# A change to a kernel

A Trainium2 kernel in Tile for eight cores. Each change is traced through the code before it is run; then its result is given, and at the end why.

## The inputs

From the reference program:

~~~python
D_MODEL = 1024
BATCH = 1
SEQ = 2048
DEPTH = 1
GRID_W = 64
CTX_LEN = 256
EPS = 1e-6
HGRN_HEADS = 4
HGRN_DK = 128
HGRN_DV = 128
HGRN_W = HGRN_HEADS * HGRN_DK
HGRN_VW = HGRN_HEADS * HGRN_DV
HGRN_CHUNK = 64
SGU_HEADS = 4
SGU_HEAD_DIM = 128
SGU_W = SGU_HEADS * SGU_HEAD_DIM
SGU_CHUNK = 128
ROWS_PER_CHUNK = SGU_CHUNK // GRID_W
MIX_W = HGRN_VW + SGU_W
IN_W = 3 * HGRN_W + 2 * HGRN_VW + 2 * SGU_W
SPLIT_POINTS = (HGRN_W, 2 * HGRN_W, 3 * HGRN_W, 3 * HGRN_W + HGRN_VW,
                3 * HGRN_W + 2 * HGRN_VW, 3 * HGRN_W + 2 * HGRN_VW + SGU_W)
N_GROUPS = 4
EXPERTS_PER_GROUP = 8
N_EXPERTS = N_GROUPS * EXPERTS_PER_GROUP
TOP_K = 2
D_EXPERT = 512
MOE_BLOCK = 128
kernel_name = 'hybrid_hgrn2_sgu_hmoe_dit'
_first_inputs = setup_float32
_narrow_inputs = setup_float32
~~~

The reference program's inputs, by name, type and shape, before any split over the cores:

~~~text
x: bfloat16 [1, 2048, 1024]
c: bfloat16 [1, 1024]
ctx: bfloat16 [1, 256, 1024]
c_ctx: bfloat16 [1024]
norm1: bfloat16 [1, 1024]
norm2: bfloat16 [1, 1024]
w_mod: bfloat16 [1, 1024, 6144]
b_mod: bfloat16 [1, 6144]
w_in: bfloat16 [1, 1024, 3584]
lb_logits: bfloat16 [1, 2, 512]
hgrn_norm: bfloat16 [1, 512]
sgu_norm: bfloat16 [1, 512]
sgu_w: bfloat16 [1, 4, 128, 128]
sgu_b: bfloat16 [1, 4, 128]
w_out: bfloat16 [1, 1024, 1024]
w_group: bfloat16 [1, 1024, 4]
b_group: bfloat16 [1, 4]
w_router: bfloat16 [1, 1024, 32]
b_router: bfloat16 [1, 32]
w_gate: bfloat16 [1, 32, 1024, 512]
w_up: bfloat16 [1, 32, 1024, 512]
w_down: bfloat16 [1, 32, 512, 1024]
final_norm: bfloat16 [1024]
~~~

## The kernel

This version passes the check below. Parts that the changes do not touch are left out, as marked.

~~~python
import numpy as np
import ml_dtypes
import concourse.bass as bass
import concourse.tile as tile
from concourse import mybir
from concourse.kernels.custom_comms.mesh import tile_mesh_allgather_device, tile_mesh_alltoall_device
BF = mybir.dt.bfloat16
F32 = mybir.dt.float32
I32 = mybir.dt.int32
U32 = mybir.dt.uint32
U16 = mybir.dt.uint16
ALU = mybir.AluOpType
ACT = mybir.ActivationFunctionType
RG = [list(range(8))]
EPS = 1e-6
ALL = ("core_a", "core_b", "hbm")
def input_shard_spec():
    return {
        "x": (None, ALL, None),
        "w_mod": (None, None, ALL),
        "w_gate": (None, None, None, None),
    }
def _consts():
    n = 256
    t = np.arange(n)[:, None]
    i = np.arange(n)[None, :]
    ch_t, ch_i = t // 64, i // 64
    A = ((ch_t == ch_i) & (t <= i)).astype(np.float32) - ((ch_t == ch_i) & (t % 64 <= 31)).astype(np.float32)
    lim = np.where(ch_i < 3, 64 * (ch_i + 1) + 31, 255)
    KT = ((t > i) & (t <= lim)).astype(np.float32)
    r = [64 * m + 31 for m in range(4)]
    G = np.stack([(np.arange(n) <= r[m]) for m in range(4)], 1).astype(np.float32)
    tt = np.arange(n)
    D = np.stack([(tt > r[0]) & (tt <= r[1]), (tt > r[1]) & (tt <= r[2]), (tt > r[2]) & (tt <= r[3]),
                  (tt > r[3])][1:] + [np.ones(n, bool)], 1).astype(np.float32)
    flip2 = lambda m: m[::-1, ::-1]
    Ab, KTb = flip2(A), flip2(KT)
    Gb = G[::-1, ::-1]
    Db = D[::-1]
    cols = {}
    parts = []
    off = 0
    def add(name, a):
        nonlocal off
        a = np.asarray(a, np.float32)
        assert a.shape[0] == 128
        cols[name] = (off, a.shape[1])
        off += a.shape[1]
        parts.append(a)
    add("I", np.eye(128))
    add("AA0", np.concatenate([A[:128, :128], -A[:128, :128]], 1))
    add("AA1", np.concatenate([Ab[:128, :128], -Ab[:128, :128]], 1))
    for d, K in ((0, KT), (1, KTb)):
        for a in range(2):
            for b in range(2):
                add(f"KT{d}{a}{b}", K[a * 128:(a + 1) * 128, b * 128:(b + 1) * 128])
    for d, (g, dd) in ((0, (G, D)), (1, (Gb, Db))):
        z = np.concatenate([g, dd], 1)
        for a in range(2):
            add(f"C{d}{a}", z[a * 128:(a + 1) * 128])
    p = np.arange(128)
    add("LT", (p[:, None] < p[None, :]))
    add("GT", (p[:, None] > p[None, :]))
    add("ONE", np.ones((128, 128)))
    same = (p[:, None] // 64) == (p[None, :] // 64)
    add("M0", same & (p[:, None] <= p[None, :]))
    add("M1", same & (p[:, None] >= p[None, :]))
    add("IOTA", np.broadcast_to(p[None, :], (128, 128)))
    add("RT", np.broadcast_to(np.arange(16)[None, :, None], (128, 16, 16)).reshape(128, 256))
    add("GID", np.broadcast_to((np.arange(32) // 8)[None], (128, 32)))
    add("RST", np.broadcast_to((np.arange(64) % 16 != 0)[None], (128, 64)))
    add("GOFF", np.broadcast_to((np.arange(64) // 16 * 512)[None], (128, 64)))
    add("P", p[:, None])
    return cols, np.concatenate(parts, 1).astype(ml_dtypes.bfloat16)
def kernel(tc, ins, outs):
    nc = tc.nc
    cols, cnp = _consts()
    cdram = nc.inline_tensor(cnp, name="ctab")
    ptab = nc.inline_tensor((np.arange(128)[:, None] + np.array([0, 128])[None]).astype(np.int32), name="ptab")
    out = outs[0][0]
    pid = nc.sync.partition_id()
    x, ctx = ins["x"][0], ins["ctx"][0]
    w_in = ins["w_in"][0].rearrange("(k p) f -> p k f", p=128)
    w_mod = ins["w_mod"][0].rearrange("(k p) f -> p k f", p=128)
    w_out = ins["w_out"][0].rearrange("(k p) f -> p k f", p=128)
    V, S, G_, T = nc.vector, nc.scalar, nc.gpsimd, nc.tensor
    H = nc.dram_tensor("h2_all", [2048, 1024], BF)
    YS = nc.dram_tensor("y_send", [2048, 1024], BF)
    YR = nc.dram_tensor("y_recv", [2048, 1024], BF)
    with tc.sbuf_pool(name="base", bufs=1) as base, tc.psum_pool(name="psum", bufs=8) as psp, \
            tc.sbuf_pool(name="wts", bufs=11) as wp:
        def ps(dt=F32):
            return psp.tile([128, 512 if dt == F32 else 1024], dt, name="bank", tag="bank")
        def chunk(k):
            return wp.tile([128, k, 4096 // k], BF, name="wchunk", tag="wchunk")
        cb = base.tile([128, cnp.shape[1]], BF, name="cb")
        def C(name, lo=0, n=None):
            o, w = cols[name]
            return cb[:, o + lo:o + (w if n is None else lo + n)]
        x_sb = base.tile([128, 2, 1024], BF, name="x_sb")
        ptb = base.tile([128, 2], I32, name="ptb")
        epst = base.tile([128, 1], F32, name="epst")
        V.memset(epst[:], EPS)
        small = lambda shape, dt, name: base.tile(shape, dt, name=name)
        from contextlib import ExitStack
        late_stack = ExitStack()
        with tc.sbuf_pool(name="pa", bufs=1) as pa:
            zs = ExitStack()
            pz = zs.enter_context(tc.sbuf_pool(name="pz", bufs=1))
            rows = pa.tile([128, 128], BF, name="rows")
            ctx_sb = pz.tile([128, 2, 1024], BF, name="ctx_sb")
            wm = [chunk(4), chunk(4)]
            wcx = pz.tile([128, 8, 320], BF, name="wcx")
            V.memset(rows[:], 0.0)
            r8 = lambda a: a.rearrange("(k p) -> k p", p=128)
            nc.sync.dma_start(out=rows[0:8, :], in_=r8(ins["c"][0]))
            nc.sync.dma_start(out=rows[8:16, :], in_=r8(ins["c_ctx"][:]))
            nc.sync.dma_start(out=cb[:], in_=cdram[:, :])
            nc.scalar.dma_start(out=rows[16:24, :], in_=r8(ins["norm1"][0]))
            nc.scalar.dma_start(out=rows[24:32, :], in_=r8(ins["norm2"][0]))
            nc.scalar.dma_start(out=rows[32:40, :], in_=r8(ins["final_norm"][:]))
            nc.scalar.dma_start(out=rows[40:44, :], in_=r8(ins["hgrn_norm"][0]))
            nc.scalar.dma_start(out=rows[44:48, :], in_=r8(ins["sgu_norm"][0]))
            nc.scalar.dma_start(out=rows[48:96, :], in_=r8(ins["b_mod"][0]))
            for k in range(0, 8, 2):
                nc.sync.dma_start(out=wm[k // 4][:, k % 4:k % 4 + 2, 0:768], in_=w_mod[:, k:k + 2])
            nc.sync.dma_start(out=x_sb[:], in_=x.rearrange("(a p) f -> p a f", p=128))
            nc.sync.dma_start(out=ptb[:], in_=ptab[:, :])
            rT = ps(BF)
            T.transpose(rT[:, 0:128], rows[:], C("I"))
            vec = pa.tile([128, 96], F32, name="vec")
            V.tensor_copy(vec[:], rT[:, 0:96])
            sg = pa.tile([128, 16], F32, name="sg")
            S.activation(sg[:], vec[:, 0:16], ACT.Tanh, scale=0.5)
            sil = pa.tile([128, 2, 8], BF, name="sil")
            silt = pa.tile([128, 16], F32, name="silt")
            V.scalar_tensor_tensor(silt[:], sg[:], 1.0, vec[:, 0:16], ALU.add, ALU.mult)
            V.tensor_scalar(sil[:].rearrange("p a b -> p (a b)"), silt[:], 0.5, None, ALU.mult)
            mps = ps()
            for j in range(6):
                for k in range(8):
                    T.matmul(mps[:, 2 * j:2 * j + 2], wm[k // 4][:, k % 4, j * 128:(j + 1) * 128], sil[:, :, k],
                             start=(k == 0), stop=(k == 7))
            mloc = pa.tile([128, 12], F32, name="mloc")
            V.tensor_copy(mloc[:], mps[:, 0:12])
            mall = pa.tile([128, 8, 12], F32, name="mall")
            tile_mesh_allgather_device(tc, mall[:], mloc[:], "R p f -> S p R f", replica_groups=RG)
            mod = pa.tile([128, 2, 48], F32, name="mod")
            for a in range(2):
                V.tensor_tensor(mod[:, a].rearrange("p (r j) -> p r j", r=8),
                                mall[:].rearrange("p r (j a) -> p a r j", a=2)[:, a],
                                vec[:, 48:96].rearrange("p (r j) -> p r j", r=8), ALU.add)
            h1T = pa.tile([128, 8, 256], BF, name="h1T")
            hcT = pz.tile([128, 8, 256], BF, name="hcT")
            A1 = pa.tile([128, 2, 8], F32, name="A1")
            for a in range(2):
                V.scalar_tensor_tensor(A1[:, a], mod[:, a, 8:16], 1.0, vec[:, 16:24], ALU.add, ALU.mult)
            nc.sync.dma_start(out=ctx_sb[:], in_=ctx.rearrange("(a p) f -> p a f", p=128))
            hh = nc.sync.snap(pid // 2)
            eh = nc.sync.snap(pid % 2)
            nc.sync.dma_start(out=wcx[:, :, 0:128], in_=w_in[:, :, bass.ds(512 + hh * 128, 128)])
            nc.sync.dma_start(out=wcx[:, :, 128:256], in_=w_in[:, :, bass.ds(1024 + hh * 128, 128)])
            nc.sync.dma_start(out=wcx[:, :, 256:320], in_=w_in[:, :, bass.ds(1536 + hh * 128 + eh * 64, 64)])
            W = {}
            for nm, c0 in (("zf", 512), ("zb", 1024), ("i", 1536), ("q", 0), ("v", 3072), ("g", 2048), ("u", 2560)):
                W[nm] = chunk(8)
                nc.sync.dma_start(out=W[nm][:], in_=w_in[:, :, c0:c0 + 512])
            wsg = pa.tile([128, 4, 128], BF, name="wsg")
            nc.sync.dma_start(out=wsg[:], in_=ins["sgu_w"][0].rearrange("h i j -> i h j"))
            bsg = pa.tile([128, 4, 128], BF, name="bsg")
            nc.sync.dma_start(out=bsg[:], in_=ins["sgu_b"][0].partition_broadcast(128))
            wo = []
            for n in range(2):
                w = chunk(8)
                nc.sync.dma_start(out=w[:], in_=w_out[:, :, n * 512:(n + 1) * 512])
                wo.append(w)
            wr = base.tile([128, 8, 36], BF, name="wr")
            nc.sync.dma_start(out=wr[:, :, 0:4], in_=ins["w_group"][0].rearrange("(k p) f -> p k f", p=128))
            nc.sync.dma_start(out=wr[:, :, 4:36], in_=ins["w_router"][0].rearrange("(k p) f -> p k f", p=128))
            brow = base.tile([1, 36], BF, name="brow")
            nc.sync.dma_start(out=brow[:, 0:4], in_=ins["b_group"][:, :])
            nc.sync.dma_start(out=brow[:, 4:36], in_=ins["b_router"][:, :])
            def rms(src, ncol, tag):
                ssq = pa.tile([128, 1], F32, name="ssq" + tag)
                junk = pa.tile([128, 1024], BF, name="junk", tag="junk", bufs=1)
                S.activation(junk[:, 0:ncol], src, ACT.Square, accum_out=ssq[:])
                lnv = pa.tile([128, 1], F32, name="lnv" + tag)
                S.activation(lnv[:], ssq[:], ACT.Ln, scale=1.0 / ncol, bias=epst[:])
                r = pa.tile([128, 1], F32, name="rst" + tag)
                S.activation(r[:], lnv[:], ACT.Exp, scale=-0.5)
                return r
            for nm, src, dst, a in (("x", x_sb, h1T, 0), ("c", ctx_sb, hcT, 1)):
                xn = pz.tile([128, 2, 1024], BF, name="xn", tag="xn", bufs=2)
                for t in range(2):
                    r = rms(src[:, t], 1024, f"n1{nm}{t}")
                    V.tensor_scalar(xn[:, t], src[:, t], r[:], None, ALU.mult)
                for k2 in range(2):
                    tp = ps(BF)
                    for kk in range(4):
                        for t in range(2):
                            T.transpose(tp[:, kk * 256 + t * 128: kk * 256 + (t + 1) * 128],
                                        xn[:, t, (k2 * 4 + kk) * 128:(k2 * 4 + kk + 1) * 128], C("I"))
                    for kk in range(4):
                        k = k2 * 4 + kk
                        V.tensor_scalar(dst[:, k], tp[:, kk * 256:(kk + 1) * 256], A1[:, a, k:k + 1],
                                        mod[:, a, k:k + 1], ALU.mult, ALU.add)
            def log_gates(zps, lf, lk, n):
                ab = pz.tile([128, 512], F32, name="ab", tag="ab", bufs=2)
                S.activation(ab[:, 0:n], zps, ACT.Abs)
                ex = pz.tile([128, 512], F32, name="ex", tag="ex", bufs=2)
                S.activation(ex[:, 0:n], ab[:, 0:n], ACT.Exp, scale=-1.0)
                ln = pz.tile([128, 512], F32, name="ln", tag="ln", bufs=2)
                S.activation(ln[:, 0:n], ex[:, 0:n], ACT.Ln, bias=1.0)
                V.scalar_tensor_tensor(lf, zps, 0.0, ln[:, 0:n], ALU.min, ALU.subtract)
                V.tensor_tensor(lk, lf, zps, ALU.subtract)
            lf = pz.tile([128, 2, 2, 512], BF, name="lf")
            lk = pz.tile([128, 2, 2, 512], BF, name="lk")
            for d in range(2):
                for t in range(2):
                    z = ps()
                    for k in range(8):
                        T.matmul(z[:], h1T[:, k, t * 128:(t + 1) * 128], W["zf" if d == 0 else "zb"][:, k],
                                 start=(k == 0), stop=(k == 7))
                    log_gates(z[:], lf[:, d, t], lk[:, d, t], 512)
            vt = pa.tile([128, 2, 512], BF, name="vt")
            vz = pz.tile([128, 2, 4, 2, 128], BF, name="vz")
            G_.memset(vz[:].rearrange("p a b c d -> p (a b c d)"), 0.0)
            for t in range(2):
                z = ps()
                for k in range(8):
                    T.matmul(z[:], h1T[:, k, t * 128:(t + 1) * 128], W["i"][:, k], start=(k == 0), stop=(k == 7))
                S.copy(vt[:, t], z[:])
                for hf in range(2):
                    sl = slice(hf * 64, hf * 64 + 64)
                    V.tensor_copy(vz[sl, t, :, hf, :], vt[sl, t].rearrange("p (h e) -> p h e", h=4))
            lfc = pz.tile([128, 2, 256], BF, name="lfc")
            lkc = pz.tile([128, 2, 256], BF, name="lkc")
            ic = pz.tile([128, 2, 64], BF, name="ic")
            for t in range(2):
                z = ps()
                for k in range(8):
                    T.matmul(z[:, 0:320], hcT[:, k, t * 128:(t + 1) * 128], wcx[:, k], start=(k == 0), stop=(k == 7))
                log_gates(z[:, 0:256], lfc[:, t], lkc[:, t], 256)
                V.tensor_copy(ic[:, t], z[:, 256:320])
            ktc = pz.tile([128, 2, 256], BF, name="ktc")
# ... lines 246 to 260 left out
            st = pz.tile([128, 2, 8, 64], F32, name="st")
# ... lines 262 to 271 left out
            gx = pa.tile([128, 2, 4, 8], F32, name="gx")
            S.activation(gx[:].rearrange("p a b c -> p (a b c)"), gp[:, 0:64], ACT.Exp)
            kt = pz.tile([128, 2, 2, 512], BF, name="kt")
# ... lines 275 to 282 left out
            spt = pa.tile([128, 2, 4, 3, 128], BF, name="spt")
            snd = pz.tile([128, 8, 2, 66], BF, name="snd")
# ... lines 285 to 302 left out
            rcv = pz.tile([128, 8, 2, 66], BF, name="rcv")
# ... lines 304 to 310 left out
            snd2 = pz.tile([128, 8, 2, 64], BF, name="snd2")
            V.tensor_copy(snd2[:].rearrange("p r d e -> p d r e"), st[:])
            rcv2 = pa.tile([128, 2, 8, 64], BF, name="rcv2")
            tile_mesh_alltoall_device(tc, rcv2[:], snd2[:], "R P S d e -> S P d R e", replica_groups=RG)
            qT = pa.tile([128, 4, 256], BF, name="qT")
# ... lines 316 to 323 left out
            E = pa.tile([128, 2, 4, 2, 2, 128], BF, name="E")
            qd = pa.tile([128, 2, 4, 256], BF, name="qd")
            qc = pa.tile([128, 2, 4, 256], BF, name="qc")
# ... lines 327 to 343 left out
            sc = pa.tile([128, 2, 2, 4, 128], BF, name="sc")
            zrow = pz.tile([1, 128], BF, name="zrow")
            V.memset(zrow[:], 0.0)
            for d in range(2):
                for t in range(2):
                    sp_ = ps()
                    T.matmul(sp_[:], zrow[:], zrow[:, 0:1].to_broadcast([1, 512]), start=True, stop=False, skip_group_check=True)
                    for h in range(4):
                        for a in range(4):
# ... lines 353 to 355 left out
                            T.matmul(sp_[32 * a:32 * a + 32, h * 128 + c0:h * 128 + c0 + n],
                                     E[:, d, h, t, 1, 32 * a:32 * a + 32],
                                     qd[:, d, h, t * 128 + c0:t * 128 + c0 + n],
                                     start=False, stop=(h == 3 and a == 3), skip_group_check=True,
                                     tile_position=(0, 32 * a))
                    V.tensor_tensor(sc[:, d, t], sp_[:].rearrange("p (a b) -> p a b", a=4),
                                    C(f"M{d}").unsqueeze(1).to_broadcast([128, 4, 128]), ALU.mult)
            zs.close()
            ls = ExitStack()
            pl = ls.enter_context(tc.sbuf_pool(name="pl", bufs=1, reuse_waits="tile"))
            pr = late_stack.enter_context(tc.sbuf_pool(name="pr", bufs=1, side="right", reuse_waits="tile"))
            zt = pl.tile([128, 1024], BF, name="zt")
            V.memset(zt[:], 0.0)
            nc.sync.dma_start(out=YS[:, :].rearrange("(a p) f -> p a f", p=128), in_=zt[:].unsqueeze(1).to_broadcast([128, 16, 1024]))
            x2 = pr.tile([128, 2, 1024], F32, name="x2")
            bc = pr.tile([128, 5, 1024], BF, name="bc")
            h2 = pr.tile([128, 2, 1024], BF, name="h2")
            wst = pl.tile([128, 4, 128], BF, name="wst")
            tp = ps(BF)
            for h in range(4):
                T.transpose(tp[:, h * 128:(h + 1) * 128], wsg[:, h], C("I"))
            V.tensor_copy(wst[:].rearrange("p a b -> p (a b)"), tp[:, 0:512])
            vn = pl.tile([128, 2, 512], BF, name="vn")
            gv = pl.tile([128, 2, 512], BF, name="gv")
            for t in range(2):
                z = ps()
                for k in range(8):
                    T.matmul(z[:], h1T[:, k, t * 128:(t + 1) * 128], W["v"][:, k], start=(k == 0), stop=(k == 7))
                S.activation(gv[:, t], z[:], ACT.Gelu_apprx_tanh)
            gu = pl.tile([128, 4, 256], BF, name="gu")
            sgl = pa.tile([128, 4, 256], BF, name="sgl")
            hgain = pa.tile([128, 4], F32, name="hgain")
            V.tensor_scalar(hgain[:], vec[:, 40:44], 0.5, None, ALU.mult)
            for nm in ("g", "u"):
                for h2_ in range(2):
                    qp = ps()
                    for hh_ in range(2):
                        h = h2_ * 2 + hh_
                        for k in range(8):
                            T.matmul(qp[:, hh_ * 256:(hh_ + 1) * 256], W[nm][:, k, h * 128:(h + 1) * 128], h1T[:, k],
                                     start=(k == 0), stop=(k == 7))
                    if nm == "u":
                        S.activation(gu[:, h2_ * 2:h2_ * 2 + 2].rearrange("p a b -> p (a b)"), qp[:], ACT.Gelu_apprx_tanh)
                    else:
                        th = pl.tile([128, 512], BF, name="th", tag="th", bufs=2)
                        S.activation(th[:], qp[:], ACT.Tanh, scale=0.5)
                        tg = pl.tile([128, 512], BF, name="tg", tag="tg", bufs=2)
                        V.scalar_tensor_tensor(tg[:], th[:], 1.0, qp[:], ALU.add, ALU.mult)
                        for hh_ in range(2):
                            h = h2_ * 2 + hh_
                            V.tensor_scalar(sgl[:, h], tg[:, hh_ * 256:(hh_ + 1) * 256], hgain[:, h:h + 1], None, ALU.mult)
            mixT = pl.tile([128, 8, 256], BF, name="mixT")
            for t in range(2):
                r = rms(gv[:, t], 512, f"sg{t}")
                V.tensor_scalar(vn[:, t], gv[:, t], r[:], None, ALU.mult)
                mp = ps()
                for h in range(4):
                    T.matmul(mp[:, h * 128:(h + 1) * 128], vn[:, t, h * 128:(h + 1) * 128], wst[:, h], start=True, stop=True)
                for h in range(4):
                    mx = pl.tile([128, 128], BF, name="mx", tag="mx", bufs=4)
                    V.scalar_tensor_tensor(mx[:], mp[:, h * 128:(h + 1) * 128], vec[:, 44 + h:45 + h], bsg[:, h],
                                           ALU.mult, ALU.add)
                    V.tensor_tensor(mixT[:, 4 + h, t * 128:(t + 1) * 128], mx[:], gu[:, h, t * 128:(t + 1) * 128], ALU.mult)
            for h in range(4):
                op = ps()
                hs = slice(h * 128, h * 128 + 128)
                mm = []
                for t in range(2):
                    for d in range(2):
                        mm.append((op[:, t * 128:(t + 1) * 128], vt[:, t, hs], sc[:, d, t, h]))
                for n in range(1, 4):
                    for d in range(2):
                        c_ = n if d == 0 else 3 - n
                        mm.append((op[:, c_ * 64:(c_ + 1) * 64], spt[:, d, h, n - 1], qd[:, d, h, c_ * 64:(c_ + 1) * 64]))
                for d in range(2):
                    mm.append((op[:, 0:256], rcv2[:, d, 2 * h:2 * h + 2, :].rearrange("p a b -> p (a b)"), qc[:, d, h]))
                for n, (o_, l_, r_) in enumerate(mm):
                    T.matmul(o_, l_, r_, start=(n == 0), stop=(n == len(mm) - 1), skip_group_check=True)
                o2 = pl.tile([128, 256], BF, name="o2", tag="o2", bufs=2)
                S.activation(o2[:], op[:, 0:256], ACT.Square, scale=128 ** -0.5)
                msp = ps()
                T.matmul(msp[:, 0:256], C("ONE"), o2[:], start=True, stop=True)
                lnv = pa.tile([128, 256], F32, name="lno", tag="lno", bufs=2)
                S.activation(lnv[:], msp[:, 0:256], ACT.Ln, bias=epst[:])
                rr = pl.tile([128, 256], BF, name="rro", tag="rro", bufs=2)
                S.activation(rr[:], lnv[:], ACT.Exp, scale=-0.5)
                t1 = pl.tile([128, 256], BF, name="t1o", tag="t1o", bufs=2)
                V.tensor_tensor(t1[:], op[:, 0:256], rr[:], ALU.mult)
                V.tensor_tensor(mixT[:, h], t1[:], sgl[:, h], ALU.mult)
            bvec = pl.tile([128, 5, 8], BF, name="bvec")
            V.tensor_copy(bvec[:, 0], mod[:, 0, 16:24])
            V.scalar_tensor_tensor(bvec[:, 1], mod[:, 0, 32:40], 1.0, vec[:, 24:32], ALU.add, ALU.mult)
            V.tensor_copy(bvec[:, 2], mod[:, 0, 24:32])
            V.tensor_copy(bvec[:, 3], mod[:, 0, 40:48])
            V.tensor_copy(bvec[:, 4], vec[:, 32:40])
            for v in range(5):
                for n in range(2):
                    bp = ps()
                    for kk in range(4):
                        T.matmul(bp[:, kk * 128:(kk + 1) * 128],
                                 bvec[:, v, n * 4 + kk:n * 4 + kk + 1].to_broadcast([128, 128]), C("I"), start=True, stop=True)
                    S.copy(bc[:, v, n * 512:(n + 1) * 512], bp[:])
            for t in range(2):
                for n in range(2):
                    op = ps()
                    ns = slice(n * 512, n * 512 + 512)
                    for k in range(8):
                        T.matmul(op[:], mixT[:, k, t * 128:(t + 1) * 128], wo[n][:, k], start=(k == 0), stop=(k == 7))
                    V.tensor_tensor(x2[:, t, ns], op[:], bc[:, 0, ns], ALU.mult)
                    V.tensor_tensor(x2[:, t, ns], x2[:, t, ns], x_sb[:, t, ns], ALU.add)
                r = rms(x2[:, t], 1024, f"n2{t}")
                hm = pl.tile([128, 1024], F32, name="hm", tag="hm", bufs=2)
# ... lines 468 to 470 left out
        for t in range(2):
            tile_mesh_allgather_device(tc, H[t * 1024:(t + 1) * 1024, :], h2[:, t], "R p f -> S (R p) f", replica_groups=RG)
        pidg = pid
        WE = []
        for e in range(4):
            g_ = chunk(8)
            u_ = chunk(8)
            d_ = chunk(4)
            ex = nc.sync.snap(pidg + 8 * e)
            for t_, nm in ((g_, "w_gate"), (u_, "w_up"), (d_, "w_down")):
                nc.sync.dma_start(out=t_[:].unsqueeze(1), in_=ins[nm][0, bass.ds(ex, 1)].rearrange("e (k p) f -> p e k f", p=128))
            WE.append((g_, u_, d_))
        with tc.sbuf_pool(name="pb", bufs=1) as pb:
            h2T = pb.tile([128, 2, 8, 128], BF, name="h2T")
            snd3 = pb.tile([128, 8, 2, 4], BF, name="snd3")
            oidx = base.tile([128, 2, 2], U32, name="oidx")
            wgt = base.tile([128, 2, 2], F32, name="wgt")
            one1 = pb.tile([1, 128], BF, name="one1")
            V.memset(one1[:], 1.0)
            for t in range(2):
                tp = ps(BF)
                for k in range(8):
                    T.transpose(tp[:, k * 128:(k + 1) * 128], h2[:, t, k * 128:(k + 1) * 128], C("I"))
                V.tensor_copy(h2T[:, t].rearrange("p a b -> p (a b)"), tp[:])
                lp = ps()
                for k in range(8):
                    T.matmul(lp[:, 0:36], h2T[:, t, k], wr[:, k], start=(k == 0), stop=False)
                T.matmul(lp[:, 0:36], one1[:], brow[:], start=False, stop=True)
                s_ = lambda shape, dt, nm: pb.tile(shape, dt, name=f"{nm}{t}")
                lg = s_([128, 8], F32, "lg")
# ... lines 501 to 511 left out
                den = s_([128, 1], F32, "den")
                S.activation(e4[:], d4[:], ACT.Exp, accum_out=den[:])
                sel = s_([128, 32], F32, "sel")
                V.tensor_scalar(sel[:], C("GID"), gif[:], None, ALU.is_equal)
# ... lines 516 to 525 left out
                ed = s_([128, 1], F32, "ed")
                S.activation(ed[:], dd[:], ACT.Exp)
                dn2 = s_([128, 1], F32, "dn2")
                V.tensor_scalar(dn2[:], ed[:], 1.0, den[:], ALU.add, ALU.mult)
# ... lines 530 to 541 left out
            rcv3 = pb.tile([128, 8, 2, 4], BF, name="rcv3")
            f3 = lambda a: a.rearrange("p r t g -> p r (t g)")
            tile_mesh_alltoall_device(tc, f3(rcv3[:]), f3(snd3[:]), None, replica_groups=RG)
            Mg = pb.tile([128, 4, 2, 8], BF, name="Mg")
# ... lines 546 to 550 left out
            tot = pb.tile([128, 64], F32, name="tot")
            V.tensor_copy(tot[:], rk[:, 64:128])
            inc = pb.tile([128, 64], F32, name="inc")
            V.tensor_tensor_scan(inc[:], C("RST"), tot[:], 0.0, ALU.mult, ALU.add)
            po = pb.tile([128, 64], F32, name="po")
# ... lines 556 to 560 left out
            pos = pb.tile([128, 16], F32, name="pos")
            V.tensor_reduce(pos[:], po[:].rearrange("p (g r) -> p r g", g=4), mybir.AxisListType.X, ALU.add)
            posi = pb.tile([128, 16], I32, name="posi")
            V.tensor_scalar(posi[:], pos[:], -4096.0, None, ALU.add)
            loi = pb.tile([128, 16], I32, name="loi")
            V.tensor_scalar(loi[:], posi[:], 127, None, ALU.bitwise_and)
            hii = pb.tile([128, 16], I32, name="hii")
            V.tensor_scalar(hii[:], posi[:], 7, None, ALU.arith_shift_right)
            lob = pb.tile([128, 16], F32, name="lob")
            V.tensor_copy(lob[:], loi[:])
            hib = pb.tile([128, 16], BF, name="hib")
            V.tensor_copy(hib[:], hii[:])
            ohl = pb.tile([128, 16, 128], BF, name="ohl")
            for r in range(16):
                V.tensor_scalar(ohl[:, r], C("IOTA"), lob[:, r:r + 1], None, ALU.is_equal)
            ohh = pb.tile([128, 16, 3, 16], BF, name="ohh")
# ... lines 577 to 583 left out
            lsb = pb.tile([128, 48], F32, name="lsb")
            V.tensor_copy(lsb[:], lst[:, 0:48])
            tk = pb.tile([128, 16], F32, name="tk")
            V.scalar_tensor_tensor(tk[:], lsb[:, 16:32], 128.0, lsb[:, 32:48], ALU.mult, ALU.add)
            emp = pb.tile([128, 16], F32, name="emp")
            V.tensor_scalar(emp[:], lsb[:, 0:16], -65536.0, 65536.0, ALU.mult, ALU.add)
            idx = pb.tile([128, 16], U32, name="idx")
            V.tensor_tensor(idx[:], tk[:], emp[:], ALU.add)
            xg = pb.tile([128, 16, 1024], BF, name="xg")
            G_.memset(xg[:].rearrange("p a b -> p (a b)"), 0.0)
            for b in range(16):
                G_.indirect_dma_start(out=xg[:, b], out_offset=None, in_=H[:, :],
                                      in_offset=bass.IndirectOffsetOnAxis(ap=idx[:, b:b + 1], axis=0),
                                      bounds_check=2047, oob_is_err=False)
            for e in range(4):
                wg_, wu_, wd_ = WE[e]
                xT = pb.tile([128, 8, 512], BF, name="xT", tag="xT", bufs=2)
                for b in range(4):
                    tp = ps(BF)
                    for k in range(8):
                        T.transpose(tp[:, k * 128:(k + 1) * 128], xg[:, e * 4 + b, k * 128:(k + 1) * 128], C("I"))
                    V.tensor_copy(xT[:, :, b * 128:(b + 1) * 128], tp[:].rearrange("p (k s) -> p k s", k=8))
                act = pb.tile([128, 4, 512], BF, name="act", tag="act", bufs=2)
                for f in range(4):
                    gp_, up_ = ps(), ps()
                    for k in range(8):
                        T.matmul(gp_[:], wg_[:, k, f * 128:(f + 1) * 128], xT[:, k], start=(k == 0), stop=(k == 7))
                    for k in range(8):
                        T.matmul(up_[:], wu_[:, k, f * 128:(f + 1) * 128], xT[:, k], start=(k == 0), stop=(k == 7))
                    sl_ = pb.tile([128, 512], BF, name="sl", tag="sl", bufs=2)
                    S.activation(sl_[:], gp_[:], ACT.Silu)
                    V.tensor_tensor(act[:, f], sl_[:], up_[:], ALU.mult)
                for b in range(4):
                    y = pb.tile([128, 1024], BF, name="y", tag="y", bufs=3)
                    for n in range(2):
                        yp = ps()
                        for f in range(4):
                            T.matmul(yp[:], act[:, f, b * 128:(b + 1) * 128], wd_[:, f, n * 512:(n + 1) * 512],
# ... lines 622 to 624 left out
                        else:
                            S.copy(y[:, 512:1024], yp[:])
                    G_.indirect_dma_start(out=YS[:, :], out_offset=bass.IndirectOffsetOnAxis(ap=idx[:, e * 4 + b:e * 4 + b + 1], axis=0),
                                          in_=y[:], in_offset=None, bounds_check=2047, oob_is_err=False)
        tile_mesh_alltoall_device(tc, YR[:, :].rearrange("(r t p) f -> r t (p f)", r=8, t=2),
                                  YS[:, :].rearrange("(t s p) f -> t s (p f)", t=2, s=8), "R t S f -> S R t f", replica_groups=RG)
        with tc.sbuf_pool(name="pc", bufs=1) as pc:
            fin = pc.tile([128, 2, 1024], BF, name="fin")
            for t in range(2):
                ya = pc.tile([128, 2, 1024], BF, name=f"ya{t}")
                for j in range(2):
                    G_.indirect_dma_start(out=ya[:, j], out_offset=None, in_=YR[:, :],
                                          in_offset=bass.IndirectOffsetOnAxis(ap=oidx[:, t, j:j + 1], axis=0),
                                          bounds_check=2047, oob_is_err=False)
                f1 = pc.tile([128, 1024], BF, name=f"f1{t}")
                V.tensor_scalar(f1[:], ya[:, 0], wgt[:, t, 0:1], None, ALU.mult)
                f2 = pc.tile([128, 1024], BF, name=f"f2{t}")
                V.scalar_tensor_tensor(f2[:], ya[:, 1], wgt[:, t, 1:2], f1[:], ALU.mult, ALU.add)
                f3_ = pc.tile([128, 1024], BF, name=f"f3{t}")
                V.tensor_tensor(f3_[:], f2[:], bc[:, 3], ALU.mult)
                x3 = pc.tile([128, 1024], F32, name=f"x3{t}")
                V.tensor_tensor(x3[:], x2[:, t], f3_[:], ALU.add)
                ssq = pc.tile([128, 1], F32, name=f"fs{t}")
                jk = pc.tile([128, 1024], BF, name=f"jk{t}")
                S.activation(jk[:], x3[:], ACT.Square, accum_out=ssq[:])
                ln_ = pc.tile([128, 1], F32, name=f"fl{t}")
                S.activation(ln_[:], ssq[:], ACT.Ln, scale=1.0 / 1024, bias=epst[:])
                rr = pc.tile([128, 1], F32, name=f"fr{t}")
                S.activation(rr[:], ln_[:], ACT.Exp, scale=-0.5)
                V.scalar_tensor_tensor(fin[:, t], x3[:], rr[:], bc[:, 4], ALU.mult, ALU.mult)
            every = pc.tile([128, 8, 2, 1024], BF, name="every")
            tile_mesh_allgather_device(tc, every[:].rearrange("p r t f -> p r (t f)"), fin[:].rearrange("p t f -> p (t f)"),
                                       "R p f -> S p R f", replica_groups=RG)
            nc.sync.dma_start(out=out.rearrange("(r t p) f -> p r t f", r=8, t=2), in_=every[:])
        late_stack.close()
~~~

## The check

Each version is built for the chip and then run in the instruction-level simulator with its race detector on. The run must end, and the outputs must be finite and agree with the reference within bounds. A version can fail by a data race, a semaphore race, a deadlock, NaN or inf, wrong values, a read of memory that it has not written, or a refusal by the build. The simulator fills memory that was never written with NaN and refuses most reads of bytes that still belong to an earlier tile. Tile gives a tile its slot at its first write; tiles of one tag take their slots in the order in which the code first writes them, while other ready work may be reordered; a deadlock over slots is found when the kernel is built.

## Change 1, to the kernel above

~~~diff
--- before.py
+++ after.py
@@ -17,7 +17,6 @@
 def input_shard_spec():
     return {
         "x": (None, ALL, None),
-        "w_mod": (None, None, ALL),
         "w_gate": (None, None, None, None),
     }
 def _consts():
@@ -53,6 +52,8 @@
     for d, K in ((0, KT), (1, KTb)):
         for a in range(2):
             for b in range(2):
+                if a != b and (a < b) == (d == 0):
+                    continue
                 add(f"KT{d}{a}{b}", K[a * 128:(a + 1) * 128, b * 128:(b + 1) * 128])
     for d, (g, dd) in ((0, (G, D)), (1, (Gb, Db))):
         z = np.concatenate([g, dd], 1)
@@ -97,6 +98,17 @@
         def C(name, lo=0, n=None):
             o, w = cols[name]
             return cb[:, o + lo:o + (w if n is None else lo + n)]
+        tc.keep_in_program_order(S.preload_act_table_set("exp_and_others"))
+        SY = mybir.DependencyInfo(mybir.DependencyClass.Sync, mybir.DependencyReason.DATA)
+        chain = []
+        def ld(out, in_, w=3, after=None):
+            d = nc.sync.dma_start(out=out, in_=in_)
+            if len(chain) >= w:
+                tc.add_manual_dep(d.ins, chain[-w].ins.name, SY, reason="pace")
+            if after is not None:
+                tc.add_manual_dep(d.ins, after.ins.name, SY, reason="after")
+            chain.append(d)
+            return d
         x_sb = base.tile([128, 2, 1024], BF, name="x_sb")
         ptb = base.tile([128, 2], I32, name="ptb")
         epst = base.tile([128, 1], F32, name="epst")
@@ -109,23 +121,23 @@
             pz = zs.enter_context(tc.sbuf_pool(name="pz", bufs=1))
             rows = pa.tile([128, 128], BF, name="rows")
             ctx_sb = pz.tile([128, 2, 1024], BF, name="ctx_sb")
-            wm = [chunk(4), chunk(4)]
+            wma = wp.tile([128, 8, 256], BF, name="wma", tag="wchunk")
             wcx = pz.tile([128, 8, 320], BF, name="wcx")
             V.memset(rows[:], 0.0)
             r8 = lambda a: a.rearrange("(k p) -> k p", p=128)
             nc.sync.dma_start(out=rows[0:8, :], in_=r8(ins["c"][0]))
             nc.sync.dma_start(out=rows[8:16, :], in_=r8(ins["c_ctx"][:]))
-            nc.sync.dma_start(out=cb[:], in_=cdram[:, :])
+            nc.sync.dma_start(out=cb[:, 0:128], in_=cdram[:, 0:128])
             nc.scalar.dma_start(out=rows[16:24, :], in_=r8(ins["norm1"][0]))
             nc.scalar.dma_start(out=rows[24:32, :], in_=r8(ins["norm2"][0]))
             nc.scalar.dma_start(out=rows[32:40, :], in_=r8(ins["final_norm"][:]))
             nc.scalar.dma_start(out=rows[40:44, :], in_=r8(ins["hgrn_norm"][0]))
             nc.scalar.dma_start(out=rows[44:48, :], in_=r8(ins["sgu_norm"][0]))
             nc.scalar.dma_start(out=rows[48:96, :], in_=r8(ins["b_mod"][0]))
-            for k in range(0, 8, 2):
-                nc.sync.dma_start(out=wm[k // 4][:, k % 4:k % 4 + 2, 0:768], in_=w_mod[:, k:k + 2])
-            nc.sync.dma_start(out=x_sb[:], in_=x.rearrange("(a p) f -> p a f", p=128))
-            nc.sync.dma_start(out=ptb[:], in_=ptab[:, :])
+            ld(wma[:], w_mod[:, :, bass.ds(pid * 256, 256)])
+            ld(x_sb[:], x.rearrange("(a p) f -> p a f", p=128))
+            ld(ctx_sb[:], ctx.rearrange("(a p) f -> p a f", p=128))
+            ld(cb[:, 128:], cdram[:, 128:])
             rT = ps(BF)
             T.transpose(rT[:, 0:128], rows[:], C("I"))
             vec = pa.tile([128, 96], F32, name="vec")
@@ -136,58 +148,64 @@
             silt = pa.tile([128, 16], F32, name="silt")
             V.scalar_tensor_tensor(silt[:], sg[:], 1.0, vec[:, 0:16], ALU.add, ALU.mult)
             V.tensor_scalar(sil[:].rearrange("p a b -> p (a b)"), silt[:], 0.5, None, ALU.mult)
-            mps = ps()
-            for j in range(6):
-                for k in range(8):
-                    T.matmul(mps[:, 2 * j:2 * j + 2], wm[k // 4][:, k % 4, j * 128:(j + 1) * 128], sil[:, :, k],
-                             start=(k == 0), stop=(k == 7))
-            mloc = pa.tile([128, 12], F32, name="mloc")
-            V.tensor_copy(mloc[:], mps[:, 0:12])
-            mall = pa.tile([128, 8, 12], F32, name="mall")
-            tile_mesh_allgather_device(tc, mall[:], mloc[:], "R p f -> S p R f", replica_groups=RG)
+            tc.keep_in_program_order(S.preload_act_table_set("natural_log_exp_and_others"))
             mod = pa.tile([128, 2, 48], F32, name="mod")
-            for a in range(2):
-                V.tensor_tensor(mod[:, a].rearrange("p (r j) -> p r j", r=8),
-                                mall[:].rearrange("p r (j a) -> p a r j", a=2)[:, a],
-                                vec[:, 48:96].rearrange("p (r j) -> p r j", r=8), ALU.add)
+            def modpart(nm, w, nj, b0):
+                mps = ps()
+                for j in range(nj):
+                    for k in range(8):
+                        T.matmul(mps[:, 2 * j:2 * j + 2], w[:, k, j * 128:(j + 1) * 128], sil[:, :, k],
+                                 start=(k == 0), stop=(k == 7))
+                mloc = pa.tile([128, 2 * nj], F32, name="mloc" + nm)
+                V.tensor_copy(mloc[:], mps[:, 0:2 * nj])
+                mall = pa.tile([128, 8, 2 * nj], F32, name="mall" + nm)
+                tile_mesh_allgather_device(tc, mall[:], mloc[:], "R p f -> S p R f", replica_groups=RG)
+                for a in range(2):
+                    V.tensor_tensor(mod[:, a, b0:b0 + 8 * nj].rearrange("p (r j) -> p r j", r=8),
+                                    mall[:].rearrange("p r (j a) -> p a r j", a=2)[:, a],
+                                    vec[:, 48 + b0:48 + b0 + 8 * nj].rearrange("p (r j) -> p r j", r=8), ALU.add)
+            modpart("a", wma, 2, 0)
             h1T = pa.tile([128, 8, 256], BF, name="h1T")
             hcT = pz.tile([128, 8, 256], BF, name="hcT")
             A1 = pa.tile([128, 2, 8], F32, name="A1")
             for a in range(2):
                 V.scalar_tensor_tensor(A1[:, a], mod[:, a, 8:16], 1.0, vec[:, 16:24], ALU.add, ALU.mult)
-            nc.sync.dma_start(out=ctx_sb[:], in_=ctx.rearrange("(a p) f -> p a f", p=128))
             hh = nc.sync.snap(pid // 2)
             eh = nc.sync.snap(pid % 2)
-            nc.sync.dma_start(out=wcx[:, :, 0:128], in_=w_in[:, :, bass.ds(512 + hh * 128, 128)])
-            nc.sync.dma_start(out=wcx[:, :, 128:256], in_=w_in[:, :, bass.ds(1024 + hh * 128, 128)])
-            nc.sync.dma_start(out=wcx[:, :, 256:320], in_=w_in[:, :, bass.ds(1536 + hh * 128 + eh * 64, 64)])
             W = {}
-            for nm, c0 in (("zf", 512), ("zb", 1024), ("i", 1536), ("q", 0), ("v", 3072), ("g", 2048), ("u", 2560)):
+            def ldw(nm, src):
                 W[nm] = chunk(8)
-                nc.sync.dma_start(out=W[nm][:], in_=w_in[:, :, c0:c0 + 512])
+                for k in range(0, 8, 4):
+                    ld(W[nm][:, k:k + 4], src[:, k:k + 4])
+            ldw("zf", w_in[:, :, 512:1024])
+            ldw("zb", w_in[:, :, 1024:1536])
+            ld(wcx[:, :, 0:128], w_in[:, :, bass.ds(512 + hh * 128, 128)])
+            ld(wcx[:, :, 128:256], w_in[:, :, bass.ds(1024 + hh * 128, 128)])
+            ld(wcx[:, :, 256:320], w_in[:, :, bass.ds(1536 + hh * 128 + eh * 64, 64)])
+            for nm, c0 in (("i", 1536), ("q", 0), ("v", 3072), ("g", 2048), ("u", 2560)):
+                ldw(nm, w_in[:, :, c0:c0 + 512])
+            ldw("mb", w_mod[:, :, bass.ds(2048 + pid * 512, 512)])
             wsg = pa.tile([128, 4, 128], BF, name="wsg")
-            nc.sync.dma_start(out=wsg[:], in_=ins["sgu_w"][0].rearrange("h i j -> i h j"))
+            ld(wsg[:], ins["sgu_w"][0].rearrange("h i j -> i h j"))
             bsg = pa.tile([128, 4, 128], BF, name="bsg")
-            nc.sync.dma_start(out=bsg[:], in_=ins["sgu_b"][0].partition_broadcast(128))
+            ld(bsg[:], ins["sgu_b"][0].partition_broadcast(128))
+            wr = base.tile([128, 8, 36], BF, name="wr")
+            ld(wr[:, :, 0:4], ins["w_group"][0].rearrange("(k p) f -> p k f", p=128))
+            ld(wr[:, :, 4:36], ins["w_router"][0].rearrange("(k p) f -> p k f", p=128))
+            brow = base.tile([1, 36], BF, name="brow")
+            ld(brow[:, 0:4], ins["b_group"][:, :])
+            ld(brow[:, 4:36], ins["b_router"][:, :])
+            ld(ptb[:], ptab[:, :])
             wo = []
             for n in range(2):
-                w = chunk(8)
-                nc.sync.dma_start(out=w[:], in_=w_out[:, :, n * 512:(n + 1) * 512])
-                wo.append(w)
-            wr = base.tile([128, 8, 36], BF, name="wr")
-            nc.sync.dma_start(out=wr[:, :, 0:4], in_=ins["w_group"][0].rearrange("(k p) f -> p k f", p=128))
-            nc.sync.dma_start(out=wr[:, :, 4:36], in_=ins["w_router"][0].rearrange("(k p) f -> p k f", p=128))
-            brow = base.tile([1, 36], BF, name="brow")
-            nc.sync.dma_start(out=brow[:, 0:4], in_=ins["b_group"][:, :])
-            nc.sync.dma_start(out=brow[:, 4:36], in_=ins["b_router"][:, :])
+                ldw(f"wo{n}", w_out[:, :, n * 512:(n + 1) * 512])
+                wo.append(W[f"wo{n}"])
             def rms(src, ncol, tag):
                 ssq = pa.tile([128, 1], F32, name="ssq" + tag)
                 junk = pa.tile([128, 1024], BF, name="junk", tag="junk", bufs=1)
-                S.activation(junk[:, 0:ncol], src, ACT.Square, accum_out=ssq[:])
-                lnv = pa.tile([128, 1], F32, name="lnv" + tag)
-                S.activation(lnv[:], ssq[:], ACT.Ln, scale=1.0 / ncol, bias=epst[:])
+                S.activation(junk[:, 0:ncol], src, ACT.Square, scale=ncol ** -0.5, accum_out=ssq[:])
                 r = pa.tile([128, 1], F32, name="rst" + tag)
-                S.activation(r[:], lnv[:], ACT.Exp, scale=-0.5)
+                G_.tensor_scalar(r[:], ssq[:], EPS, -0.5, ALU.add, ALU.pow)
                 return r
             for nm, src, dst, a in (("x", x_sb, h1T, 0), ("c", ctx_sb, hcT, 1)):
                 xn = pz.tile([128, 2, 1024], BF, name="xn", tag="xn", bufs=2)
@@ -416,6 +434,7 @@
                     V.scalar_tensor_tensor(mx[:], mp[:, h * 128:(h + 1) * 128], vec[:, 44 + h:45 + h], bsg[:, h],
                                            ALU.mult, ALU.add)
                     V.tensor_tensor(mixT[:, 4 + h, t * 128:(t + 1) * 128], mx[:], gu[:, h, t * 128:(t + 1) * 128], ALU.mult)
+            tc.keep_in_program_order(S.preload_act_table_set("natural_log_exp_and_others"))
             for h in range(4):
                 op = ps()
                 hs = slice(h * 128, h * 128 + 128)
@@ -435,13 +454,14 @@
                 S.activation(o2[:], op[:, 0:256], ACT.Square, scale=128 ** -0.5)
                 msp = ps()
                 T.matmul(msp[:, 0:256], C("ONE"), o2[:], start=True, stop=True)
+                rr = pl.tile([128, 256], BF, name="rro", tag="rro", bufs=2)
                 lnv = pa.tile([128, 256], F32, name="lno", tag="lno", bufs=2)
                 S.activation(lnv[:], msp[:, 0:256], ACT.Ln, bias=epst[:])
-                rr = pl.tile([128, 256], BF, name="rro", tag="rro", bufs=2)
                 S.activation(rr[:], lnv[:], ACT.Exp, scale=-0.5)
                 t1 = pl.tile([128, 256], BF, name="t1o", tag="t1o", bufs=2)
                 V.tensor_tensor(t1[:], op[:, 0:256], rr[:], ALU.mult)
                 V.tensor_tensor(mixT[:, h], t1[:], sgl[:, h], ALU.mult)
+            modpart("b", W["mb"], 4, 16)
             bvec = pl.tile([128, 5, 8], BF, name="bvec")
             V.tensor_copy(bvec[:, 0], mod[:, 0, 16:24])
             V.scalar_tensor_tensor(bvec[:, 1], mod[:, 0, 32:40], 1.0, vec[:, 24:32], ALU.add, ALU.mult)
@@ -478,7 +498,11 @@
             d_ = chunk(4)
             ex = nc.sync.snap(pidg + 8 * e)
             for t_, nm in ((g_, "w_gate"), (u_, "w_up"), (d_, "w_down")):
-                nc.sync.dma_start(out=t_[:].unsqueeze(1), in_=ins[nm][0, bass.ds(ex, 1)].rearrange("e (k p) f -> p e k f", p=128))
+                kk = t_.shape[1]
+                src = ins[nm][0, bass.ds(ex, 1)].rearrange("e (k p) f -> p e k f", p=128)
+                for hf in range(2):
+                    sl = slice(hf * kk // 2, (hf + 1) * kk // 2)
+                    ld(t_[:, sl].unsqueeze(1), src[:, :, sl])
             WE.append((g_, u_, d_))
         with tc.sbuf_pool(name="pb", bufs=1) as pb:
             h2T = pb.tile([128, 2, 8, 128], BF, name="h2T")
@@ -646,11 +670,9 @@
                 V.tensor_tensor(x3[:], x2[:, t], f3_[:], ALU.add)
                 ssq = pc.tile([128, 1], F32, name=f"fs{t}")
                 jk = pc.tile([128, 1024], BF, name=f"jk{t}")
-                S.activation(jk[:], x3[:], ACT.Square, accum_out=ssq[:])
-                ln_ = pc.tile([128, 1], F32, name=f"fl{t}")
-                S.activation(ln_[:], ssq[:], ACT.Ln, scale=1.0 / 1024, bias=epst[:])
+                S.activation(jk[:], x3[:], ACT.Square, scale=1 / 32, accum_out=ssq[:])
                 rr = pc.tile([128, 1], F32, name=f"fr{t}")
-                S.activation(rr[:], ln_[:], ACT.Exp, scale=-0.5)
+                G_.tensor_scalar(rr[:], ssq[:], EPS, -0.5, ALU.add, ALU.pow)
                 V.scalar_tensor_tensor(fin[:, t], x3[:], rr[:], bc[:, 4], ALU.mult, ALU.mult)
             every = pc.tile([128, 8, 2, 1024], BF, name="every")
             tile_mesh_allgather_device(tc, every[:].rearrange("p r t f -> p r (t f)"), fin[:].rearrange("p t f -> p (t f)"),
~~~

### Trace

1. Hunks in order.
- Spec: `w_mod` loses its column shard.
- `_consts`: two `KT` blocks are skipped, so later columns of `cb` move.
- `ld` is added: sync DMA plus a manual edge to the load three back. An ACT table preload is added.
- `wm` (two chunks) becomes `wma` (one tile under tag `wchunk`). `cb` loads in two parts. `x_sb` and `ctx_sb` go through `ld`.
- The modulation product splits into `modpart("a", wma, 2, 0)` and, later, `modpart("b", W["mb"], 4, 16)`.
- Weight loads go in halves. `mb` is new. `wr`, `brow` and `ptb` move.
- `rms` and the final norm: mean through the Square scale, then add and pow on GpSimd.
- A preload before the head loop; `rr` is allocated before `lnv`.
- Expert loads are halved through `ld`.

2. Shard. `w_up` has no spec entry, yet it is indexed by `bass.ds(ex, 1)` with ex = pid+8e up to 31, so a missing entry means the whole tensor. `w_mod` therefore has 6144 columns. Part a on core 7 reads 1792 to 2047; part b reads 2048+3584 = 5632 to 6143. Both stay inside.

3. Does the block order of `mod` survive? Formerly core r held blocks 6r to 6r+5. In part a, core r holds blocks 2r and 2r+1, and `mod[:, a, 0:16]` is viewed as `(r j)` with r=8, j=2, giving block 2r+j. In part b, core r holds 16+4r to 16+4r+3, and the target `16:48` gives 16+4r+j. The bias slices are `vec[:, 48:64]` and `vec[:, 64:96]`, each matching its blocks. Within `mall`, `r (j a)` matches `mps[:, 2 * j:2 * j + 2]`. The values agree with the old layout.

4. PSUM in `modpart`. For j=0, k=0 starts, and k=1..7 accumulate into columns 0:2. j=1 then starts and clears the bank's bits, as the Trainium skill states for `first_mm`, but only after the j=0 group has ended; its data stays. With nj=4 the last group is columns 6:8. Groups follow one another on one queue, and matmuls complete in program order there, so no open group loses its bits.

5. Is anything in `mod` read before part b writes it? `A1` reads 8:16 and the input norm reads k in 0:8, both from part a. Blocks 16:48 are read at `bvec`, which follows `modpart("b", ...)`. `sil`, `vec` and `mod` live in `pa`, still open there; `wst` and others in `pl` are untouched. `mlocb` and `mallb` are written after `pz` closed and `pl` opened, as `sgl` and `hgain` in `pa` already are. The two gathered buffers take 128+256 bytes, the old one 384.

6. Slots of `wchunk`, 11 of them, 8 KiB each. `wma` is 8·256·2 = 4 KiB and fits. First writes: wma, zf, zb, i, q, v, g, u, mb, wo0, wo1 = 11. Formerly 2+7+2 = 11. The 12 expert tiles follow: the first reuses wma's slot, free after part a's matmuls; the ninth can take mb's, free after part b's matmuls; the tenth and eleventh those of wo; the twelfth needs the first expert tile released by expert 0. Is there a cycle? Expert 0 needs the first three expert tiles, `xg` and no later load. Part b's matmuls read only `mb` and `sil`. Every wait points to earlier code.

7. Pacing edges. `chain` holds earlier loads only: load 0..2 carry no edge, load 3 (`cb[:, 128:]`) waits for load 0 (`wma`), load 4 (zf, half 0) for `x_sb`. A middle one, mb's first half, waits for the first half of u's predecessor group on the chain, an earlier load again. The last, half 1 of expert 3's down weights, waits for load 3 back, half 0 of its up weights. That one needs the slot of a tile freed earlier. No load waits for a later one. `after` is never passed. Could the edge be taken in the opposite direction? The language's use gives the waiting instruction first in `ld`'s order with the earlier name second; a reversed reading would contradict the label "pace".

8. `cb` in two parts: `add("I", np.eye(128))` is first, so `C("I")` is exactly columns 0:128, loaded ahead of the `rows` transpose. All other constants read the later DMA's bytes, which the dependency tracking orders.

9. Skipped `KT` blocks. For d=0, a=0, b=1 is skipped: t<128≤i, while KT needs t>i, so it is zero. For d=1, a=1, b=0 is skipped: the flipped table needs t<i, while t≥128>i, zero again. The readers are in left-out lines (275 to 282); whether they name the skipped keys is not visible. Mathematically nothing is lost.

10. Halved weight loads. `W[nm][:, k:k+4]` for k=0 and 4 covers all 8. For experts kk=8 gives slices 0:4 and 4:8; kk=4 for `w_down` gives 0:2 and 2:4. `t_[:, sl].unsqueeze(1)` has shape [128,1,4,512], as has `src[:, :, sl]`. All bytes are written before the matmuls.

11. Norms. Square with scale ncol**-0.5 accumulates the mean: 1/32 for 1024, about 0.0442 for 512. GpSimd then computes (mean+EPS)^-0.5, the old Exp(-0.5·Ln) value. Operands `ssq` and `r` are SBUF fp32, so the rule against GpSimd touching PSUM is respected. The Trainium skill does not say which ALU operations GpSimd has, pow included. The mean is positive, so no NaN comes from the power.

12. Preloads. The first tanh lies in `exp_and_others`; Ln and Exp follow under the combined set. Gelu and Silu need other sets, and the Trainium skill says a back-end pass puts a load before each activation that needs one, so an altered active set does not alter values. Swapping the `rr` and `lnv` allocations changes no first-write order within either tag.

13. Moved small loads. `ptb`, `wr` and `brow` are still loaded before their printed readers in code order; `ptb` has no printed reader before the load. `ctx_sb` is now loaded earlier, before its only printed reader, the norm.

14. Weighing. No printed line gives a certain fault. The riskiest new access is part b's late write of `mod[:, a, 16:48]`; it is closed by `modpart("b", W["mb"], 4, 16)` standing before the first `bvec` copy. What remains open is the unseen readers of the skipped `KT` names and the acceptance of pow on GpSimd, each of which would be a build refusal. The forecast is a pass.

Verdict before the run: it passes the check (chance of passing: 77 in 100).

### Result

The version was refused by the build.

~~~text
AssertionError: tensor_scalar on nc.gpsimd: op0=add and op1=pow must each be one of bypass, add, subtract, mult, max, min, is_equal, is_gt, is_ge, is_le, is_lt, the Pool engine's TENSOR_SCALAR op set (neuron-cc: NCC_IXCG966 "Instruction engine check failed (Pool)"; a bit-vector op pair is a Vector-engine-only form there, NCC_IBIR766). not_equal and the bit-vector ops run on nc.vector.tensor_scalar; divide, pow, mod and abs_max on neither engine's tensor_scalar
~~~

## Trying a fix

The build refuses `tensor_scalar` on `nc.gpsimd` with op0=add and op1=pow: pow is outside the op set it lists for that engine, and the message adds that neither engine's `tensor_scalar` takes it. The pair comes from `G_.tensor_scalar(r[:], ssq[:], EPS, -0.5, ALU.add, ALU.pow)` in `rms`, which change 1 put in place of Ln and Exp. The final norm has the same slip, writing `rr[:]`. Step 11 checked the arithmetic and left the op's acceptance open. A repair has to supply (mean + EPS)^-0.5 through accepted operations; moving the line to `V` would be refused too. The Square scale already makes `ssq` the mean, so Ln with bias `epst` and no 1/ncol scale, then Exp with scale -0.5, gives it at both places. A Sqrt would need another table set than the preloaded one.

~~~diff
--- before.py
+++ after.py
@@ -206,5 +206,7 @@
                 S.activation(junk[:, 0:ncol], src, ACT.Square, scale=ncol ** -0.5, accum_out=ssq[:])
                 r = pa.tile([128, 1], F32, name="rst" + tag)
-                G_.tensor_scalar(r[:], ssq[:], EPS, -0.5, ALU.add, ALU.pow)
+                lnv = pa.tile([128, 1], F32, name="lnv" + tag)
+                S.activation(lnv[:], ssq[:], ACT.Ln, bias=epst[:])
+                S.activation(r[:], lnv[:], ACT.Exp, scale=-0.5)
                 return r
             for nm, src, dst, a in (("x", x_sb, h1T, 0), ("c", ctx_sb, hcT, 1)):
@@ -673,5 +675,7 @@
                 S.activation(jk[:], x3[:], ACT.Square, scale=1 / 32, accum_out=ssq[:])
                 rr = pc.tile([128, 1], F32, name=f"fr{t}")
-                G_.tensor_scalar(rr[:], ssq[:], EPS, -0.5, ALU.add, ALU.pow)
+                ln_ = pc.tile([128, 1], F32, name=f"fl{t}")
+                S.activation(ln_[:], ssq[:], ACT.Ln, bias=epst[:])
+                S.activation(rr[:], ln_[:], ACT.Exp, scale=-0.5)
                 V.scalar_tensor_tensor(fin[:, t], x3[:], rr[:], bc[:, 4], ALU.mult, ALU.mult)
             every = pc.tile([128, 8, 2, 1024], BF, name="every")
~~~

Both pow lines go, and Ln and Exp are the functions that the passing kernel used for these norms on tiles of the same size, so space stays within what it held. Dropping the Ln scale avoids dividing by the column count twice. The refusal stopped the build at the first norm, so later parts are untested: the left-out readers of the `KT` tables, the paced expert loads and the late `modpart`. These keep the chance below certainty. Chance of passing: 80 in 100.

The patched version passed the check.

The run confirms that the illegal operation was the fault and that the rest of change 1 builds and passes; the patched version was not run on a chip. For the check the patch cures the fault at both printed places and adds no order beyond the data's own. It gives up only the power step on GpSimd. "The refusal stopped the build at the first norm" is likely but unproven, as the message names no call.

## Why change 1 failed

The deciding rule comes from the message: each of the two operations of a `tensor_scalar` on the Pool engine must be in its listed set. Before the change nothing printed asked for a power there: both norms took the inverse root on ScalarE as `Ln` and then `Exp` with `scale=-0.5`. The added `preload_act_table_set` lines do not bear on the refusal.

On a chip. The build refuses this version, so no program exists and nothing reaches a chip.

The trace in hindsight. Step 11 reached the deciding line. It checked the operands' memory, their dtype and the sign of the mean, and left open whether the operation is accepted. Step 14 counted that as open and still forecast a pass. Its sentence "No printed line gives a certain fault" is false: each of the two lines with `ALU.pow` on `G_` is one. The printed code gave a warning: the original version computes every printed inverse root by `Ln` and `Exp` on ScalarE, and no printed `tensor_scalar` of it uses pow on any engine, so the operation was new and unproved.

Step 7 has one slip. mb's first half has index 21 on the chain and waits for load 18, the second half of `g`, not the first half of `u`'s predecessor. It is still an earlier load, so the conclusion stands.

Step 6 ends with "Every wait points to earlier code". The twelfth expert tile, which that step itself names, waits for expert 0's matmuls, and these stand later in the code than its load. They need none of that tile, so there is still no cycle, and the patched version built and passed.

Step 10 gives the shape [128,1,4,512] for every expert half. That holds for `w_gate` and `w_up`, while a half of `w_down` is [128,1,2,1024] on both sides, so the shapes still agree. The run showed no second fault.

To carry over. When a change moves arithmetic to GpSimd's `tensor_scalar`, check each of op0 and op1 against the Pool set; pow is outside it, and by the message outside the Vector engine's `tensor_scalar` as well.
